# A change to a kernel

A Trainium2 kernel in Tile for eight cores. Each change is traced through the code before it is run; then its result is given, and at the end why.

## The inputs

From the reference program:

~~~python
D_MODEL = 1024
BATCH = 1
SEQ = 1024
DEPTH = 1
GM_WIDTH = D_MODEL
GM_GROUPS = 8
GM_GROUP_DIM = GM_WIDTH // GM_GROUPS
GM_CHUNK = 128
SSM_D_INNER = 2 * D_MODEL
SSM_HEAD_DIM = 64
SSM_HEADS = SSM_D_INNER // SSM_HEAD_DIM
SSM_GROUPS = 8
SSM_HEADS_PER_GROUP = SSM_HEADS // SSM_GROUPS
SSM_STATE = 128
SSM_CONV = 4
SSM_CHUNK = 128
SSM_CONV_DIM = SSM_D_INNER + 2 * SSM_GROUPS * SSM_STATE
N_BRANCH = 2
SPLITS = (
    GM_WIDTH,
    2 * GM_WIDTH,
    3 * GM_WIDTH,
    3 * GM_WIDTH + SSM_D_INNER,
    3 * GM_WIDTH + SSM_D_INNER + SSM_CONV_DIM,
    3 * GM_WIDTH + SSM_D_INNER + SSM_CONV_DIM + SSM_HEADS,
    3 * GM_WIDTH + SSM_D_INNER + SSM_CONV_DIM + SSM_HEADS + D_MODEL,
)
N_IN = 3 * GM_WIDTH + SSM_D_INNER + SSM_CONV_DIM + SSM_HEADS + N_BRANCH * D_MODEL
EPS = 1e-6
kernel_name = "hybrid_gmlp_ssd_gated_merge"
_drawn_inputs = setup_float32
def setup_float32(seed: int = 0) -> dict:
    key = jax.random.key(0)
    ks = jax.random.split(key, 24)
    nrm = jax.random.normal
    L, D = DEPTH, D_MODEL
    dt0 = jnp.exp(jax.random.uniform(ks[10], (L, SSM_HEADS), minval=np.log(1e-3), maxval=np.log(1e-1)))
    return {
        "x": nrm(ks[0], (BATCH, SEQ, D), jnp.float32),
        "c": nrm(ks[1], (BATCH, D), jnp.float32),
        "ada_w": nrm(ks[2], (L, D, 3 * D), jnp.float32) * D ** -0.5,
        "ada_b": 0.01 * nrm(ks[3], (L, 3 * D), jnp.float32),
        "norm_w": 1.0 + 0.1 * nrm(ks[4], (L, D), jnp.float32),
        "w_in": nrm(ks[5], (L, D, N_IN), jnp.float32) * D ** -0.5,
        "gm_ln_w": 1.0 + 0.1 * nrm(ks[6], (L, GM_WIDTH), jnp.float32),
        "gm_ln_b": 0.01 * nrm(ks[7], (L, GM_WIDTH), jnp.float32),
        "gm_ws": nrm(ks[8], (L, GM_GROUPS, GM_CHUNK, GM_CHUNK), jnp.float32) * GM_CHUNK ** -0.5,
        "gm_bs": 1.0 + 0.1 * nrm(ks[9], (L, GM_GROUPS, GM_CHUNK), jnp.float32),
        "conv_w": nrm(ks[11], (L, SSM_CONV, SSM_CONV_DIM), jnp.float32) * SSM_CONV ** -0.5,
        "conv_b": 0.01 * nrm(ks[12], (L, SSM_CONV_DIM), jnp.float32),
        "dt_bias": dt0 + jnp.log(-jnp.expm1(-dt0)),
        "a_log": jnp.log(jax.random.uniform(ks[13], (L, SSM_HEADS), minval=1.0, maxval=16.0)),
        "d_skip": 1.0 + 0.1 * nrm(ks[14], (L, SSM_HEADS), jnp.float32),
        "ssm_norm_w": 1.0 + 0.1 * nrm(ks[15], (L, SSM_D_INNER), jnp.float32),
        "w_proj_a": nrm(ks[16], (L, GM_WIDTH, D), jnp.float32) * GM_WIDTH ** -0.5,
        "w_proj_b": nrm(ks[17], (L, SSM_D_INNER, D), jnp.float32) * SSM_D_INNER ** -0.5,
        "w_out": nrm(ks[18], (L, D, D), jnp.float32) * D ** -0.5,
        "final_norm_w": 1.0 + 0.1 * nrm(ks[19], (D,), jnp.float32),
    }
def setup_float32(seed=0):
    import zlib
    import numpy as np
    out = dict(_drawn_inputs(seed))
    spreads = {}
    factors = {'ada_b': 5.493,
     'gm_ln_w': 3.422,
     'gm_ln_b': 39.527,
     'conv_b': 24.003,
     'd_skip': 20.294,
     'gm_bs': 2.72}
    for name, (base, spread) in spreads.items():
        noise = np.random.default_rng([zlib.crc32(name.encode()), seed]).standard_normal(out[name].shape)
        drawn = base * np.exp(spread * noise) if base else spread * noise
        out[name] = __import__('jax').numpy.asarray(drawn.astype(out[name].dtype))
    for name, factor in factors.items():
        out[name] = (out[name] * factor).astype(out[name].dtype)
    return out
def setup_inputs():
    return {k: jnp.asarray(v).astype(jnp.bfloat16) for k, v in setup_float32(0).items()}
~~~

## The kernel

This version passes the check below.

~~~python
import concourse.bass as bass
import concourse.tile as tile
from concourse import mybir
from concourse.libnrt import PhysicalAddress, get_dma_mask_from_physical, logical_to_physical_core_id
from concourse.masks import make_identity
A = mybir.AluOpType
F = mybir.ActivationFunctionType
bf = mybir.dt.bfloat16
f32 = mybir.dt.float32
def chip_core(arm, r):
    phys = logical_to_physical_core_id(arm.logical - arm.logical % 8 + r, arm.node_id_4)
    return PhysicalAddress.from_phys(phys, node_id=arm.node_id_4)
GRP = [list(range(8))]
R8 = ("core_a", "core_b", "hbm")
EPS = 1e-6
def input_shard_spec():
    return {
        "x": (None, R8, None),
        "gm_ln_w": (None, R8),
        "gm_ln_b": (None, R8),
        "gm_ws": (None, R8, None, None),
        "gm_bs": (None, R8, None),
        "dt_bias": (None, R8),
        "a_log": (None, R8),
        "d_skip": (None, R8),
        "ssm_norm_w": (None, R8),
    }
def kernel(tc, ins, outs):
    nc = tc.nc
    V, S, T, P = nc.vector, nc.scalar, nc.tensor, nc.gpsimd
    nc_allow = nc.allow_low_precision("bf16 operands, fp32 accumulation") if hasattr(nc, "allow_low_precision") else None
    x = ins["x"][0]
    w_in = ins["w_in"][0]
    out = outs[0][0]
    SY = nc.sync
    ET = mybir.EngineType
    ENG = {ET.PE, ET.Activation, ET.DVE, ET.Pool, ET.SP}
    def after(late, early, why):
        tc.add_manual_dep(late.ins, early.ins.name, mybir.DependencyInfo(mybir.DependencyClass.Sync, mybir.DependencyReason.DATA), reason=why)
    with tc.sbuf_pool(name="sb", bufs=1) as sb, tc.sbuf_pool(name="wk", bufs=2) as wk, tc.tile_pool(name="dr", bufs=1, space=bass.MemoryType.DRAM) as dr, tc.psum_pool(name="mmp", bufs=4) as mmp, tc.manual_schedule(engines=ENG):
        cn = sb.tile([8, 128], bf, name="cn")
        nw = sb.tile([8, 128], bf, name="nw")
        dtb = sb.tile([128, 3, 4], bf, name="dtb")
        xown = sb.tile([128, 1024], bf, name="xown")
        pid = SY.partition_id()
        S.dma_start(out=xown[:], in_=x)
        S.dma_start(out=cn[:], in_=ins["c"][0].rearrange("(k p) -> k p", p=128))
        S.dma_start(out=nw[:], in_=ins["norm_w"][0].rearrange("(k p) -> k p", p=128))
        S.dma_start(out=dtb[:, 1, :], in_=ins["a_log"][:].to_broadcast([128, 4]))
        w_v = w_in.rearrange("(k p) c -> p k c", p=128)
        ada_v = ins["ada_w"][0].rearrange("(k p) n -> p k n", p=128)
        ada = sb.tile([128, 8, 384], bf, name="ada", tag="ada")
        adab = sb.tile([1, 384], bf, name="adab")
        SY.dma_start(out=ada[:, :, 0:256], in_=ada_v[:, :, bass.ds(pid * 256, 256)])
        SY.dma_start(out=adab[:, 0:256], in_=ins["ada_b"][:, bass.ds(pid * 256, 256)])
        w_xbc = sb.tile([128, 8, 512], bf, name="w_xbc", tag="wx")
        def wload(tile_ap, base, mul):
            return SY.dma_start(out=tile_ap, in_=w_v[:, :, bass.ds(pid * mul + base, tile_ap.shape[-1])])
        wload(w_xbc[:, :, 384:512], 8192, 128)
        wload(w_xbc[:, :, 256:384], 7168, 128)
        w_tok = sb.tile([128, 8, 388], bf, name="w_tok")
        w_cm = sb.tile([128, 4, 8, 128], bf, name="w_cm")
        warm = sb.tile([128, 512], bf, name="warm")
        V.memset(warm[:], 0.0)
        ident = sb.tile([128, 128], bf, name="ident")
        make_identity(nc, ident[:])
        id8 = sb.tile([8, 8], f32, name="id8")
        make_identity(nc, id8[:])
        mhalf = sb.tile([128, 8], f32, name="mhalf")
        P.memset(mhalf[:], -0.5)
        xbc = sb.tile([128, 4, 3 + 1024], bf, name="xbc", tag="xbc")
        P.memset(xbc[:, :, 0:3], 0.0)
        ones = sb.tile([128, 128], bf, name="ones")
        P.memset(ones[:], 1.0)
        U = sb.tile([128, 128], bf, name="U")
        P.affine_select(out=U[:], in_=ones[:], pattern=[[1, 128]], compare_op=A.is_ge, fill=0.0, base=0, channel_multiplier=-1)
        L = sb.tile([128, 128], bf, name="L")
        P.affine_select(out=L[:], in_=ones[:], pattern=[[-1, 128]], compare_op=A.is_gt, fill=0.0, base=0, channel_multiplier=1)
        hT = sb.tile([128, 4, 8, 2, 128], bf, name="hT", tag="big2")
        hown = sb.tile([128, 4, 2, 128], bf, name="hown")
        def ht(k, lo, hi):
            return hT[:, k // 2, lo:hi, k % 2, :]
        cvo = sb.tile([128, 4, 1024], bf, name="cvo")
        szt = sb.tile([128, 8, 256], bf, name="szt")
        vg = sb.tile([128, 8, 128], bf, name="vg", tag="vg")
        gu = sb.tile([128, 1024], bf, name="gu", tag="gux")
        ug = sb.tile([128, 1024], bf, name="ug")
        SA = sb.tile([128, 8, 1, 128], bf, name="SA")
        S1 = sb.tile([128, 8, 2, 128], bf, name="S1")
        S2 = sb.tile([128, 8, 2, 128], bf, name="S2")
        def mm(shape=(128, 512), dt_=f32):
            return mmp.tile(list(shape), dt_, name="mm")
        def rsq_a(src, scale, bias, n):
            tmp = wk.tile([128, 8], f32, name="rsq")
            V.tensor_scalar(tmp[:, 0:n], src, scale, bias, A.mult, A.add)
            return tmp
        def rsq_b(dst, tmp, n):
            P.tensor_tensor(dst, tmp[:, 0:n], mhalf[:, 0:n], A.pow)
        def gather(dst, src, pat):
            with tc.collective(replica_groups=GRP, shared_outs=[dst], sems=1) as cc:
                inc = cc.remote_dma_broadcast_einops(dst, src, remote_sem=cc.sems[0], repeat=pat)
                cc.wait_inc(cc.sems[0], inc, acquire=[dst])
        def a2a(dst, src):
            with tc.collective(replica_groups=GRP, shared_outs=[dst], sems=1) as cc:
                inc = cc.remote_dma_broadcast_einops(dst.rearrange("p r a t -> p r (a t)"), src.rearrange("p r a t -> p r (a t)"), remote_sem=cc.sems[0], rearrange="R P S F -> S P R F")
                cc.wait_inc(cc.sems[0], inc, acquire=[dst])
        def warmup(n):
            ps = mm()
            for _ in range(n):
                T.matmul(ps[:], lhsT=warm[:, 0:128], rhs=warm[:], start=True, stop=True)
        mrow = sb.tile([1, 256], f32, name="mrow")
        mall = sb.tile([8, 256], f32, name="mall")
        ccm = tc.collective(replica_groups=GRP, shared_outs=[mall[:], hT[:]], sems=5)
        cc = ccm.__enter__()
        warmup(6)
        cnp = mm((128, 1024), bf)
        T.transpose(cnp[:, 0:8], cn[:], ident[0:8, 0:8])
        cs = sb.tile([128, 8], bf, name="cs")
        S.activation(cs[:], cnp[:, 0:8], F.Silu)
        aneg = sb.tile([128, 4], f32, name="aneg")
        S.activation(aneg[:], dtb[:, 1, :], F.Exp)
        ss = sb.tile([128, 1], f32, name="ss")
        rst = sb.tile([128, 1], f32, name="rst")
        junk = wk.tile([128, 1024], bf, name="junkd", bufs=1)
        V.scalar_tensor_tensor(junk[:], xown[:], 1.0, xown[:], A.mult, A.mult, accum_out=ss[:])
        rsq_b(rst[:], rsq_a(ss[:], 1.0 / 1024, EPS, 1), 1)
        xn = wk.tile([128, 1024], bf, name="xsn")
        V.tensor_scalar(xn[:], xown[:], rst[:], None, A.mult)
        warmup(3)
        mps = mm()
        for k in range(8):
            T.matmul(mps[0:1, 0:256], lhsT=cs[:, k:k + 1], rhs=ada[:, k, 0:256], start=(k == 0), stop=(k == 7))
        mr = V.tensor_tensor(mrow[:], mps[0:1, 0:256], adab[:, 0:256], A.add)
        inc = cc.remote_dma_broadcast_einops(mall[:], mrow[:], remote_sem=cc.sems[0], repeat="R p f -> S (R p) f")
        cc.wait_inc(cc.sems[0], inc, acquire=[mall[:]])
        pac = tc.psum_pool(name="pa", bufs=1)
        pa = pac.__enter__()
        nwp = pa.tile([128, 1024], bf, name="nwp")
        T.transpose(nwp[:, 0:8], nw[:], ident[0:8, 0:8])
        normw = sb.tile([128, 8], f32, name="normw")
        V.tensor_copy(normw[:], nwp[:, 0:8])
        xps = [pa.tile([128, 4, 128], bf, name=f"xps{q}") for q in range(2)]
        for k in range(8):
            T.transpose(xps[k % 2][:, k // 2, :], xn[:, k * 128:(k + 1) * 128], ident[:])
        warmup(3)
        mtp = pa.tile([128, 16], f32, name="mtp")
        for j in range(2):
            T.transpose(mtp[:, j:16:2], mall[:, j * 128:(j + 1) * 128], id8[:])
        warmup(10)
        amul = sb.tile([128, 8], f32, name="amul")
        shf = sb.tile([128, 8], f32, name="shf")
        V.scalar_tensor_tensor(amul[:], mtp[:, 8:16], 1.0, normw[:], A.add, A.mult)
        V.tensor_copy(shf[:], mtp[:, 0:8])
        incs = []
        for k in range(8):
            o, i = hown[:, k // 2, k % 2, :], xps[k % 2][:, k // 2, :]
            if k % 2:
                he = V.tensor_scalar(o, i, amul[:, k:k + 1], shf[:, k:k + 1], A.mult, A.add)
                p = k // 2
                incs.append(cc.remote_dma_broadcast_einops(hT[:, p].rearrange("p r a t -> p r (a t)"), hown[:, p].rearrange("p a t -> p (a t)"), remote_sem=cc.sems[1 + p], repeat="R p f -> S p R f"))
            else:
                S.activation(o, i, F.Identity, scale=amul[:, k:k + 1], bias=shf[:, k:k + 1])
        pre_silu = sb.tile([128, 1], f32, name="pre_silu")
        S.activation(pre_silu[:], mhalf[:, 0:1], F.Silu)
        cwb = sb.tile([128, 4, 5], bf, name="cwb")
        cw_v = ins["conv_w"][0].rearrange("t c -> c t")
        cb_v = ins["conv_b"][:].rearrange("o c -> c o")
        def cwload(i):
            base, mul = ((0, 256), (128, 256), (2048, 128), (3072, 128))[i]
            a = SY.dma_start(out=cwb[:, i, 0:4], in_=cw_v[bass.ds(pid * mul + base, 128), :])
            SY.dma_start(out=cwb[:, i, 4:5], in_=cb_v[bass.ds(pid * mul + base, 128), :])
            return a
        xs_v = w_v[:, :, bass.ds(pid * 256 + 5120, 256)]
        after(SY.dma_start(out=w_xbc[:, 0:4, 0:256], in_=xs_v[:, 0:4]), mr, "modulation row goes out first")
        after(cwload(3), he, "the normalized rows go out first")
        cwload(2)
        SY.dma_start(out=w_xbc[:, 4:8, 0:256], in_=xs_v[:, 4:8])
        cwload(0)
        cwload(1)
        wload(w_tok[:, :, 384:388], 9216, 4)
        wload(w_tok[:, :, 256:384], 1024, 128)
        wload(w_cm[:, 0], 0, 128)
        for i, n in ((0, "dt_bias"), (2, "d_skip")):
            SY.dma_start(out=dtb[:, i, :], in_=ins[n][:].to_broadcast([128, 4]))
        wload(w_cm[:, 1], 2048, 128)
        gws = sb.tile([128, 128], bf, name="gws")
        SY.dma_start(out=gws[:], in_=ins["gm_ws"][0, 0])
        gbs = sb.tile([2, 128], bf, name="gbs")
        P.memset(gbs[:], 0.0)
        SY.dma_start(out=gbs[0:1, :], in_=ins["gm_bs"][0])
        onb = sb.tile([2, 128], bf, name="onb")
        P.memset(onb[:], 1.0)
        SY.dma_start(out=onb[1:2, :], in_=ins["gm_ln_b"][:])
        sel = sb.tile([128, 2], bf, name="sel")
        P.memset(sel[:], 1.0)
        P.memset(sel[:, 0:1], 0.0)
        lnwb = sb.tile([128, 128], bf, name="lnwb")
        SY.dma_start(out=lnwb[:], in_=ins["gm_ln_w"][:].to_broadcast([128, 128]))
        wload(w_tok[:, :, 0:256], 3072, 256)
        wload(w_cm[:, 2], 9248, 128)
        wload(w_cm[:, 3], 10272, 128)
        SY.dma_start(out=ada[:, :, 256:384], in_=ada_v[:, :, bass.ds(pid * 128 + 2048, 128)])
        SY.dma_start(out=adab[:, 256:384], in_=ins["ada_b"][:, bass.ds(pid * 128 + 2048, 128)])
        snw = sb.tile([128, 2], bf, name="snw")
        SY.dma_start(out=snw[:], in_=ins["ssm_norm_w"][0].rearrange("(i p) -> p i", p=128))
        wpa = sb.tile([128, 8, 1024], bf, name="wpa")
        wpb = sb.tile([128, 16, 1024], bf, name="wpb")
        fnw = sb.tile([128, 1024], bf, name="fnw")
        def proj_cm(w_ap, h, ps, ks=range(8)):
            for k in ks:
                T.matmul(ps[:], lhsT=w_ap(k), rhs=ht(k, h * 4, h * 4 + 4), start=(k == 0), stop=(k == 7))
        def xbc_proj(i, h):
            ps = mm()
            proj_cm(lambda k: w_xbc[:, k, i * 128:(i + 1) * 128], h, ps)
            return ps
        def xbc_evac(i, h, ps):
            S.activation(xbc[:, i, 3 + h * 512:3 + (h + 1) * 512], ps[:], F.Identity)
        caccs = {}
        def conv(i, h, eng):
            o = h * 512
            out_ = cvo[:, i, o:o + 512]
            tap = lambda t: xbc[:, i, o + t:o + t + 512]
            if eng is P:
                acc = wk.tile([128, 512], bf, name="caccp")
                P.tensor_scalar(acc[:], tap(0), cwf[:, i, 0:1], cwf[:, i, 4:5], A.mult, A.add)
                for t in range(1, 4):
                    tm = wk.tile([128, 512], bf, name="ctmpp")
                    P.tensor_scalar(tm[:], tap(t), cwf[:, i, t:t + 1], 0.0, A.mult, A.add)
                    a2 = wk.tile([128, 512], bf, name="caccp")[:] if t < 3 else out_
                    P.tensor_tensor(a2, acc[:] if t == 1 else acc, tm[:], A.add)
                    acc = a2
                return
            c = [c0s.pop((i, h))] + [wk.tile([128, 512], bf, name=f"cv{t}", bufs=1) for t in (1, 2, 3)]
            V.tensor_scalar(c[1][:], tap(1), cwf[:, i, 1:2], None, A.mult)
            V.tensor_scalar(c[2][:], tap(2), cwf[:, i, 2:3], None, A.mult)
            V.tensor_tensor(c[1][:], c[1][:], c[0][:], A.add)
            V.tensor_scalar(c[3][:], tap(3), cwf[:, i, 3:4], None, A.mult)
            V.tensor_tensor(c[2][:], c[2][:], c[1][:], A.add)
            V.tensor_tensor(out_, c[3][:], c[2][:], A.add)
        c0s = {}
        def ctap(i, h):
            c0 = wk.tile([128, 512], bf, name="cv0", bufs=3)
            S.activation(c0[:], xbc[:, i, h * 512:h * 512 + 512], F.Identity, scale=cwf[:, i, 0:1], bias=cwf[:, i, 4:5])
            c0s[(i, h)] = c0
        def csilu(i, h):
            o = cvo[:, i, h * 512:(h + 1) * 512]
            S.activation(o, o, F.Silu)
        def v_proj(p):
            ps = mm((128, 2, 132))
            for q in range(2):
                c = p * 2 + q
                for k in range(8):
                    T.matmul(ps[:, q, :], lhsT=hT[:, k // 2, c, k % 2, :], rhs=w_tok[:, k, 256:388], start=(k == 0), stop=(k == 7))
            return ps
        def v_evac(p, ps):
            S.activation(vg[:, p * 2:p * 2 + 2, :], ps[:, :, 0:128], F.Identity)
            V.tensor_tensor(dt[:, p * 2:p * 2 + 2, :], ps[:, :, 128:132], dtb[:, 0, :].unsqueeze(1).to_broadcast([128, 2, 4]), A.add)
        dt = sb.tile([128, 8, 4], f32, name="dt")
        cwf = sb.tile([128, 4, 5], f32, name="cwf")
        def xbc_k(i, ps, ks):
            for k in ks:
                T.matmul(ps[:], lhsT=w_xbc[:, k, i * 128:(i + 1) * 128], rhs=ht(k, 0, 4), start=(k == 0), stop=(k == 7))
        def arrived(p):
            cc.wait_inc(cc.sems[1 + p], incs[p], acquire=[hT[:, p]])
        first = (3, 2, 0, 1)
        xp = {}
        for p in range(2):
            arrived(p)
            for i in first:
                if p == 0:
                    xp[i] = mm()
                xbc_k(i, xp[i], (p * 2, p * 2 + 1))
        arrived(2)
        arrived(3)
        ccm.__exit__(None, None, None)
        for i in first:
            xbc_k(i, xp[i], range(4, 8))
        P.tensor_copy(cwf[:, 2:4], cwb[:, 2:4])
        P.tensor_copy(cwf[:, 0:2], cwb[:, 0:2])
        xbc_evac(3, 0, xp[3])
        conv(3, 0, P)
        for i in (2, 0, 1):
            xbc_evac(i, 0, xp[i])
            ctap(i, 0)
            conv(i, 0, V)
        bsa = sb.tile([128, 8, 48], f32, name="bsa")
        gall = sb.tile([1, 8, 128], bf, name="gall")
        cbx = tc.collective(replica_groups=GRP, shared_outs=[bsa[:], gall[:]], sems=2)
        ccb = cbx.__enter__()
        pC = xbc_proj(3, 1)
        csilu(2, 0)
        csilu(0, 0)
        xbc_evac(3, 1, pC)
        conv(3, 1, P)
        pB = xbc_proj(2, 1)
        csilu(1, 0)
        xbc_evac(2, 1, pB)
        ctap(2, 1)
        conv(2, 1, V)
        p0 = xbc_proj(0, 1)
        csilu(3, 0)
        xbc_evac(0, 1, p0)
        ctap(0, 1)
        conv(0, 1, V)
        p1 = xbc_proj(1, 1)
        csilu(2, 1)
        xbc_evac(1, 1, p1)
        ctap(1, 1)
        conv(1, 1, V)
        csilu(0, 1)
        for p in range(4):
            vps = v_proj(p)
            v_evac(p, vps)
            if p == 1:
                csilu(1, 1)
        csilu(3, 1)
        pac.__exit__(None, None, None)
        wo = sb.tile([128, 8, 1024], bf, name="wo", tag="big1")
        wlist = [(dst, ins[src][0].rearrange("(k p) c -> p k c", p=128), i) for dst, src, n in ((wpa, "w_proj_a", 4), (wpb, "w_proj_b", 8), (wo, "w_out", 4)) for i in range(n)]
        def wbig(lo, hi):
            first = None
            for dst, v, i in wlist[lo:hi]:
                d = SY.dma_start(out=dst[:, i * 2:(i + 1) * 2, :], in_=v[:, i * 2:(i + 1) * 2, :])
                first = first or d
            return first
        wbig(0, 6)
        snf = sb.tile([128, 2], f32, name="snf")
        P.tensor_scalar(snf[:], snw[:], 0.5, 0.0, A.mult, A.add)
        dskc = sb.tile([128, 2], f32, name="dskc")
        P.tensor_copy(dskc[0:64, :], dtb[0:64, 2, 0:4:2])
        P.tensor_copy(dskc[64:128, :], dtb[64:128, 2, 1:4:2])
        dgd = sb.tile([128, 2, 128], bf, name="dgd")
        for i in range(2):
            P.tensor_scalar(dgd[:, i, :], ident[:], dskc[:, i:i + 1], 0.0, A.mult, A.add)
        adt = sb.tile([128, 8, 4], f32, name="adt")
        ahi = sb.tile([128, 8, 4], bf, name="ahi")
        alo = sb.tile([128, 8, 4], bf, name="alo")
        S.activation(dt[:], dt[:], F.Softplus)
        V.scalar_tensor_tensor(adt[:], dt[:], -1.0, aneg[:].unsqueeze(1).to_broadcast([128, 8, 4]), A.mult, A.mult)
        V.tensor_copy(ahi[:], adt[:])
        V.tensor_tensor(alo[:], adt[:], ahi[:], A.subtract)
        pu = []
        for h in range(2):
            pu.append(mm())
            proj_cm(lambda k: w_cm[:, 0, k, :], h, pu[h])
        S.activation(vg[:], vg[:], F.Gelu_apprx_tanh)
        bst = sb.tile([128, 8, 6], f32, name="bst")
        for h in range(2):
            S.activation(gu[:, h * 512:(h + 1) * 512], pu[h][:], F.Gelu_apprx_tanh)
        ecum = sb.tile([128, 3, 8, 4], f32, name="ecum")
        dte = sb.tile([128, 8, 4], bf, name="dte")
        pb_ = tc.psum_pool(name="pb", bufs=1)
        pb = pb_.__enter__()
        r4 = lambda ap: ap.rearrange("p (r q) -> p r q", r=4)
        st32 = sb.tile([128, 256], f32, name="st32")
        X = {}
        def f_gz(h):
            def go():
                psz = mm()
                proj_cm(lambda k: w_cm[:, 1, k, :], h, psz)
                thg = wk.tile([128, 512], bf, name="thg", tag="caccp")
                def ea():
                    S.activation(thg[:], psz[:], F.Tanh, scale=0.5)
                def ed():
                    sl = slice(h * 512, (h + 1) * 512)
                    gz = wk.tile([128, 512], bf, name="gz", tag="ctmpp")
                    V.scalar_tensor_tensor(gz[:], thg[:], 1.0, psz[:], A.add, A.mult)
                    V.tensor_tensor(ug[:, sl], gu[:, sl], gz[:], A.mult)
                return ea, ed
            return go
        def f_sz(p):
            def go():
                psz = mm((128, 2, 256))
                for q in range(2):
                    c = p * 2 + q
                    for k in range(8):
                        T.matmul(psz[:, q, :], lhsT=hT[:, k // 2, c, k % 2, :], rhs=w_tok[:, k, 0:256], start=(k == 0), stop=(k == 7))
                thz = wk.tile([128, 2, 256], bf, name="thg", tag="caccp")
                def ea():
                    S.activation(thz[:], psz[:], F.Tanh, scale=0.5)
                def ed():
                    V.scalar_tensor_tensor(szt[:, p * 2:p * 2 + 2, :], thz[:], 1.0, psz[:], A.add, A.mult)
                return ea, ed
            return go
        def f_gate(g, h, ks=range(8)):
            def go():
                ps = mm()
                proj_cm(lambda k: w_cm[:, 2 + g, k, :], h, ps, ks)
                X["gp"] = ps
                def ea():
                    S.activation(S1[:, h * 4:(h + 1) * 4, g, :], ps[:].rearrange("p (c t) -> p c t", t=128), F.Tanh, scale=0.5)
                return ea, None
            return go
        def pre(k):
            tk = slice(k * 128, (k + 1) * 128)
            tp = X["tb"]
            for i in (2, 0, 1):
                T.transpose(tp[:, i * 128:(i + 1) * 128], cvo[:, i, tk], ident[:])
            cbp = X["sm"][:, 256:384]
            T.matmul(cbp, lhsT=cvo[:, 2, tk], rhs=cvo[:, 3, tk], start=True, stop=True)
            X[k] = dict(tp=tp, cbp=cbp)
        def la(k):
            La = wk.tile([128, 4, 128], bf, name="La", bufs=4)
            P.tensor_tensor(La[:], L[:].unsqueeze(1).to_broadcast([128, 4, 128]), ahi[:, k, :].unsqueeze(2).to_broadcast([128, 4, 128]), A.mult)
            return La
        def dif(k, La):
            d = pb.tile([128, 4, 128], f32, name="dif", tag="dif")
            for r in range(4):
                T.matmul(d[:, r, :], lhsT=La[:, r, :], rhs=U[:], start=True, stop=True)
            X[k]["dif"] = d
        def send_pe(i2):
            tp2 = mm((128, 256), bf)
            for i in range(2):
                T.transpose(tp2[:, i * 128:(i + 1) * 128], X[i2]["yn"][:, i * 128:(i + 1) * 128], ident[:])
            X[i2]["tp2"] = tp2
        def send_ev(i2):
            for i in range(2):
                S.activation(S2[:, i2, i, :], X[i2]["tp2"][:, i * 128:(i + 1) * 128], F.Identity, scale=snf[:, i:i + 1])
        def norm(c):
            yn = wk.tile([128, 256], bf, name="yn", bufs=3)
            S.activation(yn[:], X[c]["yz"][:], F.Identity, scale=X[c]["ry"][:])
            X[c]["yn"] = yn
        def y_pe(j, bank="yp"):
            xj = X[j]
            tj = slice(j * 128, (j + 1) * 128)
            if j < 7:
                xj["csp"] = X["sm"][:, 0:256]
                T.matmul(xj["csp"], lhsT=xj["btk"][:], rhs=xj["xdd"][:].rearrange("p r q -> p (r q)"), start=True, stop=True)
            yp = pb.tile([128, 512], f32, name="yp", tag=bank)
            for i in range(2):
                T.matmul(yp[:, i * 128:(i + 1) * 128], lhsT=cvo[:, i, tj], rhs=dgd[:, i, :], start=(i == 0), stop=False, skip_group_check=True)
            for r in range(4):
                T.matmul(yp[:, r * 64:(r + 1) * 64], lhsT=xj["M"][:, r, :], rhs=xj["xd"][:, r, :], start=False, stop=(j == 0 and r == 3), skip_group_check=True)
            if j > 0:
                T.matmul(yp[:, 256:512], lhsT=cvo[:, 3, tj], rhs=X[j - 1]["stb"][:], start=False, stop=True, skip_group_check=True)
            xj["yp"] = yp
        def y_dve(j):
            yp = X[j]["yp"]
            yz = wk.tile([128, 256], bf, name="yz", bufs=3)
            X[j]["yz"] = yz
            if j == 0:
                return (lambda: None, lambda: None, lambda: V.tensor_tensor(yz[:], yp[:, 0:256], szt[:, j, :], A.mult))
            t1 = wk.tile([128, 256], f32, name="t1", bufs=1)
            t2 = wk.tile([128, 256], bf, name="t2", bufs=2)
            return (lambda: V.tensor_tensor(r4(t1[:]), r4(yp[:, 256:512]), ecum[:, 0, j, :].unsqueeze(2).to_broadcast([128, 4, 64]), A.mult),
                    lambda: V.tensor_tensor(t2[:], t1[:], yp[:, 0:256], A.add),
                    lambda: V.tensor_tensor(yz[:], t2[:], szt[:, j, :], A.mult))
        def y_sq(j):
            junk2 = wk.tile([128, 256], bf, name="junk2", bufs=1)
            sy = wk.tile([128, 1], f32, name="sy")
            S.activation(junk2[:], X[j]["yz"][:], F.Square, scale=0.5, accum_out=sy[:])
            X[j]["sy"] = sy
        def y_rs(j):
            tq = rsq_a(X[j]["sy"][:], 1.0 / 256, EPS, 1)
            ry = wk.tile([128, 1], f32, name="ry", bufs=3)
            rsq_b(ry[:], tq, 1)
            X[j]["ry"] = ry
        def decay(j):
            if 0 < j < 7:
                P.tensor_tensor(r4(st32[:]), r4(st32[:]), ecum[:, 2, j, :].unsqueeze(2).to_broadcast([128, 4, 64]), A.mult)
        def slot(k, filler, fev, extra_pe=None, extra_dve=None, late=False):
            j = k - 1
            La = X["La", k]
            X["sm"] = pb.tile([128, 384], f32, name="sm")
            X["tb"] = pb.tile([128, 384], bf, name="tb")
            pre(k)
            dif(k, La)
            if j >= 0:
                y_pe(j)
            if k >= 3:
                send_pe(k - 3)
            ev = filler() if filler else None
            if extra_pe:
                extra_pe()
            fa, fd = fev
            E = wk.tile([128, 4, 128], bf, name="E")
            S.activation(E[:], X[k]["dif"][:], F.Exp)
            fa()
            xd = wk.tile([128, 4, 64], bf, name="xd")
            V.tensor_tensor(xd[:], r4(X[k]["tp"][:, 0:256]), dt[:, k, :].unsqueeze(2).to_broadcast([128, 4, 64]), A.mult)
            X[k]["xd"] = xd
            btk = wk.tile([128, 128], bf, name="btk")
            V.tensor_copy(btk[:], X[k]["tp"][:, 256:384])
            X[k]["btk"] = btk
            if 0 <= j < 7:
                if j == 0:
                    V.tensor_copy(st32[:], X[j]["csp"])
                else:
                    V.tensor_tensor(st32[:], st32[:], X[j]["csp"], A.add)
                stb = wk.tile([128, 256], bf, name="stb")
                S.copy(stb[:], st32[:])
                X[j]["stb"] = stb
            xdd = wk.tile([128, 4, 64], bf, name="xdd")
            P.tensor_tensor(xdd[:], xd[:], dte[:, k, :].unsqueeze(2).to_broadcast([128, 4, 64]), A.mult)
            X[k]["xdd"] = xdd
            decay(j + 1)
            nla = {0: 3, 2: 4, 3: 5, 4: 6, 5: 7}.get(k)
            if nla:
                X["La", nla] = la(nla)
            ys = y_dve(j) if j >= 0 else [lambda: None] * 3
            cbm = wk.tile([128, 128], bf, name="cbm")
            M = wk.tile([128, 4, 128], bf, name="M")
            X[k]["M"] = M
            ys[0]()
            V.tensor_tensor(cbm[:], X[k]["cbp"], U[:], A.mult)
            ys[1]()
            V.tensor_tensor(M[:], E[:], cbm[:].unsqueeze(1).to_broadcast([128, 4, 128]), A.mult)
            ys[2]()
            if k >= 2:
                norm(k - 2)
            if k >= 3 and not late:
                send_ev(k - 3)
            if late:
                pass
            else:
                if j >= 0:
                    y_sq(j)
                if fd:
                    fd()
                if j >= 0:
                    y_rs(j)
            if extra_dve:
                extra_dve()
            return ev
        grow = sb.tile([1, 128], bf, name="grow")
        def gate_pe():
            X["gps"] = mm()
            for k in range(8):
                T.matmul(X["gps"][0:1, 0:128], lhsT=cs[:, k:k + 1], rhs=ada[:, k, 256:384], start=(k == 0), stop=(k == 7))
        X["La", 0] = la(0)
        X["La", 1] = la(1)
        X["La", 2] = la(2)
        gate_pe()
        e1 = f_gz(0)()
        cum = pb.tile([128, 3, 32], f32, name="sm")
        for q, m in enumerate((U, L, ones)):
            T.matmul(cum[:, q, :], lhsT=m[:], rhs=ahi[:].rearrange("p a b -> p (a b)"), start=True, stop=False)
            T.matmul(cum[:, q, :], lhsT=m[:], rhs=alo[:].rearrange("p a b -> p (a b)"), start=False, stop=True)
        S.activation(ecum[:].rearrange("p q a b -> p q (a b)"), cum[:], F.Exp)
        for c in range(8):
            V.bn_stats(bst[:, c, :], vg[:, c, :])
        V.tensor_tensor(grow[:], X["gps"][0:1, 0:128], adab[:, 256:384], A.add)
        V.tensor_scalar(grow[:], grow[:], 0.5, None, A.mult)
        inc = ccb.remote_dma_broadcast_einops(bsa[:], bst[:].rearrange("p a b -> p (a b)"), remote_sem=ccb.sems[0], repeat="R p f -> S p R f")
        inc2 = ccb.remote_dma_broadcast_einops(gall[:], grow[:], remote_sem=ccb.sems[1], repeat="R p f -> S p R f")
        ccb.wait_inc(ccb.sems[0], inc, acquire=[bsa[:]])
        ccb.wait_inc(ccb.sems[1], inc2, acquire=[gall[:]])
        cbx.__exit__(None, None, None)
        gateb = sb.tile([128, 1024], bf, name="gateb")
        gdr = dr.tile([1, 1024], bf, name="gdr")
        V.tensor_copy(dte[:], ecum[:, 1])
        e2 = f_sz(0)()
        e1[0]()
        e1[1]()
        WT = sb.tile([128, 128], bf, name="WT")
        gbh = sb.tile([2, 128], bf, name="gbh")
        mv = sb.tile([128, 8, 2], f32, name="mv")
        rv = sb.tile([128, 8], f32, name="rv")
        nmr = sb.tile([128, 8], f32, name="nmr")
        vn = sb.tile([128, 8, 128], bf, name="vn")
        spp = {}
        def tpw():
            X["tpw"] = mm((128, 1024), bf)
            T.transpose(X["tpw"][:, 0:128], gws[:], ident[:])
        def ln_a():
            for c in range(8):
                X["ba", c] = V.bn_aggr(mv[:, c, :], bsa[:, :, c * 6:(c + 1) * 6])
            X["tv"] = rsq_a(mv[:, :, 1], 1.0, EPS, 8)
        def ln_r():
            rsq_b(rv[:], X["tv"], 8)
        def ln_w():
            V.scalar_tensor_tensor(WT[:], X["tpw"][:, 0:128], 0.5, U[:], A.mult, A.mult)
        def ln_n():
            V.scalar_tensor_tensor(nmr[:], mv[:, :, 0], -1.0, rv[:], A.mult, A.mult)
        def ln_b(cd, ca):
            for c in cd:
                V.tensor_scalar(vn[:, c, :], vg[:, c, :], mv[:, c, 0:1], rv[:, c:c + 1], A.subtract, A.mult)
            for c in ca:
                S.activation(vn[:, c, :], vg[:, c, :], F.Identity, scale=rv[:, c:c + 1], bias=nmr[:, c:c + 1])
        def wsum():
            X["ws"] = mm((2, 128))
            T.matmul(X["ws"][:], lhsT=sel[:], rhs=WT[:], start=True, stop=True)
        def ln_g():
            V.scalar_tensor_tensor(gbh[:], gbs[:], 0.5, X["ws"][:], A.mult, A.add)
        def ln_c(h):
            hs = slice(h * 4, h * 4 + 4)
            V.tensor_tensor(vn[:, hs, :], vn[:, hs, :], lnwb[:].unsqueeze(1).to_broadcast([128, 4, 128]), A.mult)
        def spatial_pe(h):
            ps = mm()
            T.matmul(ps[:], lhsT=onb[:], rhs=gbh[:].unsqueeze(1).to_broadcast([2, 4, 128]), start=True, stop=False, skip_group_check=True)
            for q in range(4):
                T.matmul(ps[:, q * 128:(q + 1) * 128], lhsT=vn[:, h * 4 + q, :], rhs=WT[:], start=False, stop=(q == 3), skip_group_check=True)
            spp[h] = ps
        def spatial_a(h):
            sp = wk.tile([128, 512], bf, name="cv1", bufs=1)
            S.copy(sp[:], spp[h][:])
            spp[h] = sp
        def spatial_p(h):
            P.tensor_tensor(SA[:, h * 4:(h + 1) * 4, 0, :], spp[h][:].rearrange("p (c t) -> p c t", t=128), ug[:, h * 512:(h + 1) * 512].rearrange("p (c t) -> p c t", t=128), A.mult)
        def spatial_ev(h):
            V.tensor_tensor(SA[:, h * 4:(h + 1) * 4, 0, :], spp[h][:].rearrange("p (c t) -> p c t", t=128), ug[:, h * 512:(h + 1) * 512].rearrange("p (c t) -> p c t", t=128), A.mult)
        RA = sb.tile([128, 8, 1, 128], bf, name="RA")
        R1 = sb.tile([128, 8, 2, 128], bf, name="R1", tag="ada")
        R2 = sb.tile([128, 8, 2, 128], bf, name="R2", tag="xbc")
        mg = sb.tile([128, 8, 128], bf, name="mg", tag="vg")
        def projA(half, js=range(4), pA=None):
            pA = pA or mm((128, 4, 128))
            for jj in js:
                j = half * 4 + jj
                for q in range(8):
                    T.matmul(pA[:, jj, :], lhsT=wpa[:, q, j * 128:(j + 1) * 128], rhs=RA[:, q, 0, :], start=(q == 0), stop=(q == 7))
            return pA
        mas = {}
        def projA_ev(half, pA):
            ma = wk.tile([128, 4, 128], f32, name="ma", tag="xsn")
            V.scalar_tensor_tensor(ma[:], R1[:, half * 4:half * 4 + 4, 0, :], 1.0, pA[:], A.add, A.mult)
            mas[half] = ma
        def seq(*fs):
            def go():
                for f in fs:
                    f()
            return go
        def fl(f, *a):
            return lambda: f(*a)
        ev = slot(0, f_gz(1), e2, extra_pe=tpw, extra_dve=ln_a)
        after(wbig(6, 16), X["ba", 0], "the statistics go out first")
        SY.dma_start(out=fnw[:], in_=ins["final_norm_w"][:].unsqueeze(0).to_broadcast([128, 1024]))
        SY.dma_start(out=gdr[:], in_=gall[:].rearrange("o r f -> o (r f)"))
        SY.dma_start(out=gateb[:], in_=gdr[:].to_broadcast([128, 1024]))
        ev = slot(1, f_sz(1), ev, extra_dve=seq(ln_w, ln_r))
        ev = slot(2, f_gate(0, 0), ev, extra_pe=wsum, extra_dve=seq(ln_n, fl(ln_b, (0,), (1,))))
        ev = slot(3, f_sz(2), ev, extra_dve=seq(ln_g, fl(ln_b, (2, 3, 4), (5,)), fl(ln_c, 0)))
        ev = slot(4, f_gate(0, 1), ev, extra_pe=fl(spatial_pe, 0), extra_dve=seq(fl(ln_b, (6,), (7,)), fl(ln_c, 1), fl(spatial_ev, 0)))
        ev = slot(5, f_sz(3), ev, extra_pe=fl(spatial_pe, 1), extra_dve=fl(spatial_a, 1))
        szed = ev[1]
        ev = slot(6, f_gate(1, 0, range(4)), ev, late=True, extra_dve=seq(fl(spatial_p, 1), fl(a2a, RA[:], SA[:])))
        X["sm"] = pb.tile([128, 384], f32, name="sm")
        X["tb"] = pb.tile([128, 384], bf, name="tb")
        pre(7)
        dif(7, X["La", 7])
        y_pe(6)
        send_pe(4)
        proj_cm(lambda k: w_cm[:, 3, k, :], 0, X["gp"], range(4, 8))
        E = wk.tile([128, 4, 128], bf, name="E")
        S.activation(E[:], X[7]["dif"][:], F.Exp)
        xd = wk.tile([128, 4, 64], bf, name="xd")
        V.tensor_tensor(xd[:], r4(X[7]["tp"][:, 0:256]), dt[:, 7, :].unsqueeze(2).to_broadcast([128, 4, 64]), A.mult)
        X[7]["xd"] = xd
        cbm = wk.tile([128, 128], bf, name="cbm")
        V.tensor_tensor(cbm[:], X[7]["cbp"], U[:], A.mult)
        V.tensor_tensor(st32[:], st32[:], X[6]["csp"], A.add)
        M = wk.tile([128, 4, 128], bf, name="M")
        X[7]["M"] = M
        V.tensor_tensor(M[:], E[:], cbm[:].unsqueeze(1).to_broadcast([128, 4, 128]), A.mult)
        y_sq(5)
        stb = wk.tile([128, 256], bf, name="stb")
        S.copy(stb[:], st32[:])
        X[6]["stb"] = stb
        send_ev(3)
        y6 = y_dve(6)
        y6[0]()
        y_rs(5)
        szed()
        y6[1]()
        y_pe(7, "dif")
        evl = f_gate(1, 1)()
        y7 = y_dve(7)
        y7[0]()
        y7[1]()
        norm(5)
        send_pe(5)
        pA = {}
        pA[0] = projA(0)
        y7[2]()
        y6[2]()
        cc2 = tc.collective(replica_groups=GRP, shared_outs=[R2[:]], sems=1)
        cx2 = cc2.__enter__()
        sy2 = sb.tile([128, 2], f32, name="sy2")
        ry2 = sb.tile([128, 2], f32, name="ry2")
        send_ev(4)
        ev[0]()
        junk2 = wk.tile([128, 256], bf, name="junk2", bufs=1)
        S.activation(junk2[:], X[7]["yz"][:], F.Square, scale=0.5, accum_out=sy2[:, 1:2])
        junk4 = wk.tile([128, 256], bf, name="t2")
        V.scalar_tensor_tensor(junk4[:], X[6]["yz"][:], 0.25, X[6]["yz"][:], A.mult, A.mult, accum_out=sy2[:, 0:1])
        rsq_b(ry2[:], rsq_a(sy2[:], 1.0 / 256, EPS, 2), 2)
        send_ev(5)
        for j, eng in ((6, S), (7, V)):
            yn = wk.tile([128, 256], bf, name="yn", bufs=3)
            if j == 6:
                S.activation(yn[:], X[j]["yz"][:], F.Identity, scale=ry2[:, 0:1])
            else:
                V.tensor_scalar(yn[:], X[j]["yz"][:], ry2[:, 1:2], None, A.mult)
            X[j]["yn"] = yn
        send_pe(6)
        send_pe(7)
        send_ev(6)
        for i in range(2):
            V.tensor_scalar(S2[:, 7, i, :], X[7]["tp2"][:, i * 128:(i + 1) * 128], snf[:, i:i + 1], None, A.mult)
        inc = cx2.remote_dma_broadcast_einops(R2[:].rearrange("p r a t -> p r (a t)"), S2[:].rearrange("p r a t -> p r (a t)"), remote_sem=cx2.sems[0], rearrange="R P S F -> S P R F")
        cx2.wait_inc(cx2.sems[0], inc, acquire=[R2[:]])
        cc2.__exit__(None, None, None)
        evl[0]()
        rt = sb.tile([128, 1], f32, name="rt")
        S.activation(rt[:], mhalf[:, 0:1], F.Sqrt, scale=-1.0)
        pA[1] = projA(1)
        for k in range(8):
            V.tensor_tensor(wo[:, k, :], wo[:, k, :], gateb[:], A.mult)
        a2a(R1[:], S1[:])
        projA_ev(0, pA[0])
        projA_ev(1, pA[1])
        pb_.__exit__(None, None, None)
        poc = tc.psum_pool(name="po", bufs=1)
        po = poc.__enter__()
        xf = sb.tile([128, 1024], bf, name="xf", tag="gux")
        so = sb.tile([128, 5], f32, name="so")
        for qt in range(4):
            pB = mm((128, 2, 128))
            for jj in range(2):
                j = qt * 2 + jj
                for q in range(16):
                    T.matmul(pB[:, jj, :], lhsT=wpb[:, q, j * 128:(j + 1) * 128], rhs=R2[:, q // 2, q % 2, :], start=(q == 0), stop=(q == 15))
            mb = wk.tile([128, 2, 128], f32, name="mb", tag="cv0", bufs=3)
            V.scalar_tensor_tensor(mb[:], R1[:, qt * 2:qt * 2 + 2, 1, :], 1.0, pB[:], A.add, A.mult)
            V.tensor_tensor(mg[:, qt * 2:qt * 2 + 2, :], mas[qt // 2][:, qt % 2 * 2:qt % 2 * 2 + 2, :], mb[:], A.add)
        fall = sb.tile([128, 8, 1024], bf, name="fall", tag="big2")
        ccm = tc.collective(replica_groups=GRP, shared_outs=[fall[:]], sems=8)
        cc = ccm.__enter__()
        cuts = (0, 256, 512, 768, 896, 1024)
        pos = [po.tile([128, 256], f32, name=f"pos{n}") for n in range(4)] + [mm((128, 128))]
        def wout(n, ks):
            for k in ks:
                T.matmul(pos[n][:, 0:cuts[n + 1] - cuts[n]], lhsT=mg[:, k, :], rhs=wo[:, k, cuts[n]:cuts[n + 1]], start=False, stop=(k == 7), skip_group_check=True)
        def wres(n):
            T.matmul(pos[n][:, 0:cuts[n + 1] - cuts[n]], lhsT=ident[:], rhs=xown[:, cuts[n]:cuts[n + 1]], start=True, stop=False, skip_group_check=True)
        s3 = sb.tile([128, 1], f32, name="s3")
        def wsq(n):
            w = cuts[n + 1] - cuts[n]
            junk3 = wk.tile([128, 256], bf, name="junk3", tag="junk2", bufs=1)
            S.activation(junk3[:, 0:w], pos[n][:, 0:w], F.Square, accum_out=so[:, n:n + 1])
        def wxf(n):
            V.tensor_tensor(xf[:, cuts[n]:cuts[n + 1]], pos[n][:, 0:cuts[n + 1] - cuts[n]], fnw[:, cuts[n]:cuts[n + 1]], A.mult)
        for n in range(5):
            wres(n)
        for ks in (range(0, 6), range(6, 8)):
            for n in range(2):
                wout(n, ks)
        for n in range(2, 5):
            wout(n, range(8))
        for n in range(4):
            wsq(n)
            wxf(n)
        wsq(4)
        V.tensor_reduce(out=s3[:], in_=so[:, 0:4], axis=mybir.AxisListType.X, op=A.add)
        V.tensor_scalar(s3[:], s3[:], 1024 * EPS, 1.0 / 1024, A.add, A.mult)
        S.activation(rt[:], so[:, 4:5], F.Sqrt, scale=1.0 / 1024, bias=s3[:])
        wxf(4)
        ro = sb.tile([128, 1], f32, name="ro")
        V.reciprocal(ro[:], rt[:])
        fin = [sb.tile([128, 512], bf, name=f"fin{h}") for h in range(2)]
        for h in range(2):
            V.tensor_scalar(fin[h][:], xf[:, h * 512:(h + 1) * 512], ro[:], None, A.mult)
        parts = ((1,), (2, 3), (4, 5), (6, 7))
        for arm in tc.SwitchCoreId([ET.Pool, ET.SP, ET.Activation]):
            rank = arm.logical % 8
            root = chip_core(arm, 0)
            if rank:
                g = [rank in p for p in parts].index(True)
                for h in range(2):
                    cc.remote_dma(fall[:, rank, h * 512:(h + 1) * 512], fin[h][:], remote_sem=cc.sems[h * 4 + g], pid=root.pnc, routing_id=root.rid, dma_engine_mask=get_dma_mask_from_physical(arm.pa.phys, root.phys))
            else:
                for h, eng in ((0, SY), (1, S)):
                    eng.dma_start(out=out[0:128, h * 512:(h + 1) * 512], in_=fin[h][:])
                cc.wait_entry_barrier(synchronizes=[fall[:]])
                for h, eng in ((0, SY), (1, S)):
                    for g, p in enumerate(parts):
                        n = sum(get_dma_mask_from_physical(chip_core(arm, r).phys, root.phys).bit_count() for r in p)
                        blk = fall[:, p[0]:p[-1] + 1, h * 512:(h + 1) * 512]
                        cc.wait_inc(cc.sems[h * 4 + g], n, acquire=[blk])
                        eng.dma_start(out=out[p[0] * 128:(p[-1] + 1) * 128, h * 512:(h + 1) * 512].rearrange("(r p) f -> p r f", p=128), in_=blk)
        ccm.__exit__(None, None, None)
        poc.__exit__(None, None, None)
~~~

## The check

Each version is built for the chip and then run in the instruction-level simulator with its race detector on. The run must end, and the outputs must be finite and agree with the reference within bounds. A version can fail by a data race, a semaphore race, a deadlock, NaN or inf, wrong values, a read of memory that it has not written, or a refusal by the build. The simulator fills memory that was never written with NaN and refuses most reads of bytes that still belong to an earlier tile. Tile gives a tile its slot at its first write; tiles of one tag take their slots in the order in which the code first writes them, while other ready work may be reordered; a deadlock over slots is found when the kernel is built.

## Change 1, to the kernel above

~~~diff
--- before.py
+++ after.py
@@ -90,11 +90,10 @@
         S2 = sb.tile([128, 8, 2, 128], bf, name="S2")
         def mm(shape=(128, 512), dt_=f32):
             return mmp.tile(list(shape), dt_, name="mm")
-        def rsq_a(src, scale, bias, n):
+        def rsq(dst, src):
+            n = src.shape[-1]
             tmp = wk.tile([128, 8], f32, name="rsq")
-            V.tensor_scalar(tmp[:, 0:n], src, scale, bias, A.mult, A.add)
-            return tmp
-        def rsq_b(dst, tmp, n):
+            P.tensor_scalar(tmp[:, 0:n], src, EPS, 0.0, A.add, A.add)
             P.tensor_tensor(dst, tmp[:, 0:n], mhalf[:, 0:n], A.pow)
         def gather(dst, src, pat):
             with tc.collective(replica_groups=GRP, shared_outs=[dst], sems=1) as cc:
@@ -122,8 +121,8 @@
         ss = sb.tile([128, 1], f32, name="ss")
         rst = sb.tile([128, 1], f32, name="rst")
         junk = wk.tile([128, 1024], bf, name="junkd", bufs=1)
-        V.scalar_tensor_tensor(junk[:], xown[:], 1.0, xown[:], A.mult, A.mult, accum_out=ss[:])
-        rsq_b(rst[:], rsq_a(ss[:], 1.0 / 1024, EPS, 1), 1)
+        V.scalar_tensor_tensor(junk[:], xown[:], 1.0 / 1024, xown[:], A.mult, A.mult, accum_out=ss[:])
+        rsq(rst[:], ss[:])
         xn = wk.tile([128, 1024], bf, name="xsn")
         V.tensor_scalar(xn[:], xown[:], rst[:], None, A.mult)
         warmup(3)
@@ -442,18 +441,18 @@
                 return (lambda: None, lambda: None, lambda: V.tensor_tensor(yz[:], yp[:, 0:256], szt[:, j, :], A.mult))
             t1 = wk.tile([128, 256], f32, name="t1", bufs=1)
             t2 = wk.tile([128, 256], bf, name="t2", bufs=2)
+            X[j]["t2"] = t2
             return (lambda: V.tensor_tensor(r4(t1[:]), r4(yp[:, 256:512]), ecum[:, 0, j, :].unsqueeze(2).to_broadcast([128, 4, 64]), A.mult),
                     lambda: V.tensor_tensor(t2[:], t1[:], yp[:, 0:256], A.add),
                     lambda: V.tensor_tensor(yz[:], t2[:], szt[:, j, :], A.mult))
         def y_sq(j):
             junk2 = wk.tile([128, 256], bf, name="junk2", bufs=1)
             sy = wk.tile([128, 1], f32, name="sy")
-            S.activation(junk2[:], X[j]["yz"][:], F.Square, scale=0.5, accum_out=sy[:])
+            S.activation(junk2[:], X[j]["yz"][:], F.Square, scale=0.5 / 16, accum_out=sy[:])
             X[j]["sy"] = sy
         def y_rs(j):
-            tq = rsq_a(X[j]["sy"][:], 1.0 / 256, EPS, 1)
             ry = wk.tile([128, 1], f32, name="ry", bufs=3)
-            rsq_b(ry[:], tq, 1)
+            rsq(ry[:], X[j]["sy"][:])
             X[j]["ry"] = ry
         def decay(j):
             if 0 < j < 7:
@@ -565,9 +564,8 @@
         def ln_a():
             for c in range(8):
                 X["ba", c] = V.bn_aggr(mv[:, c, :], bsa[:, :, c * 6:(c + 1) * 6])
-            X["tv"] = rsq_a(mv[:, :, 1], 1.0, EPS, 8)
         def ln_r():
-            rsq_b(rv[:], X["tv"], 8)
+            rsq(rv[:], mv[:, :, 1])
         def ln_w():
             V.scalar_tensor_tensor(WT[:], X["tpw"][:, 0:128], 0.5, U[:], A.mult, A.mult)
         def ln_n():
@@ -603,11 +601,11 @@
         R1 = sb.tile([128, 8, 2, 128], bf, name="R1", tag="ada")
         R2 = sb.tile([128, 8, 2, 128], bf, name="R2", tag="xbc")
         mg = sb.tile([128, 8, 128], bf, name="mg", tag="vg")
-        def projA(half, js=range(4), pA=None):
+        def projA(half, pA=None, lo=0, hi=32):
             pA = pA or mm((128, 4, 128))
-            for jj in js:
+            for jj in range(4):
                 j = half * 4 + jj
-                for q in range(8):
+                for q in range(max(0, lo - jj * 8), min(8, hi - jj * 8)):
                     T.matmul(pA[:, jj, :], lhsT=wpa[:, q, j * 128:(j + 1) * 128], rhs=RA[:, q, 0, :], start=(q == 0), stop=(q == 7))
             return pA
         mas = {}
@@ -658,6 +656,7 @@
         X[6]["stb"] = stb
         send_ev(3)
         y6 = y_dve(6)
+        yz6, t26 = X[6]["yz"], X[6]["t2"]
         y6[0]()
         y_rs(5)
         szed()
@@ -670,27 +669,24 @@
         norm(5)
         send_pe(5)
         pA = {}
-        pA[0] = projA(0)
+        pA[0] = projA(0, hi=26)
+        X[6]["yz"] = yz6
+        P.tensor_tensor(yz6[:], t26[:], szt[:, 6, :], A.mult)
         y7[2]()
-        y6[2]()
         cc2 = tc.collective(replica_groups=GRP, shared_outs=[R2[:]], sems=1)
         cx2 = cc2.__enter__()
         sy2 = sb.tile([128, 2], f32, name="sy2")
         ry2 = sb.tile([128, 2], f32, name="ry2")
-        send_ev(4)
+        for j in (6, 7):
+            junk2 = wk.tile([128, 256], bf, name="junk2", bufs=1)
+            S.activation(junk2[:], X[j]["yz"][:], F.Square, scale=0.5 / 16, accum_out=sy2[:, j - 6:j - 5])
+        rsq(ry2[:], sy2[:])
         ev[0]()
-        junk2 = wk.tile([128, 256], bf, name="junk2", bufs=1)
-        S.activation(junk2[:], X[7]["yz"][:], F.Square, scale=0.5, accum_out=sy2[:, 1:2])
-        junk4 = wk.tile([128, 256], bf, name="t2")
-        V.scalar_tensor_tensor(junk4[:], X[6]["yz"][:], 0.25, X[6]["yz"][:], A.mult, A.mult, accum_out=sy2[:, 0:1])
-        rsq_b(ry2[:], rsq_a(sy2[:], 1.0 / 256, EPS, 2), 2)
         send_ev(5)
-        for j, eng in ((6, S), (7, V)):
+        evl[0]()
+        for j in (6, 7):
             yn = wk.tile([128, 256], bf, name="yn", bufs=3)
-            if j == 6:
-                S.activation(yn[:], X[j]["yz"][:], F.Identity, scale=ry2[:, 0:1])
-            else:
-                V.tensor_scalar(yn[:], X[j]["yz"][:], ry2[:, 1:2], None, A.mult)
+            V.tensor_scalar(yn[:], X[j]["yz"][:], ry2[:, j - 6:j - 5], None, A.mult)
             X[j]["yn"] = yn
         send_pe(6)
         send_pe(7)
@@ -700,9 +696,9 @@
         inc = cx2.remote_dma_broadcast_einops(R2[:].rearrange("p r a t -> p r (a t)"), S2[:].rearrange("p r a t -> p r (a t)"), remote_sem=cx2.sems[0], rearrange="R P S F -> S P R F")
         cx2.wait_inc(cx2.sems[0], inc, acquire=[R2[:]])
         cc2.__exit__(None, None, None)
-        evl[0]()
         rt = sb.tile([128, 1], f32, name="rt")
         S.activation(rt[:], mhalf[:, 0:1], F.Sqrt, scale=-1.0)
+        projA(0, pA[0], lo=26)
         pA[1] = projA(1)
         for k in range(8):
             V.tensor_tensor(wo[:, k, :], wo[:, k, :], gateb[:], A.mult)
~~~

### Trace

1. The diff, in order.
 - `rsq_a`/`rsq_b` become `rsq(dst, src)`. Both halves run on Pool, with a `wk` tile of tag "rsq" (2 slots), and the scale is gone.
 - The input norm moves `1.0 / 1024` into the V square sum feeding `ss`.
 - `y_dve` stores `X[j]["t2"]`; `y_sq` uses scale `0.5 / 16`; `y_rs` calls `rsq`.
 - `ln_a` loses its affine; `ln_r` calls `rsq(rv[:], mv[:, :, 1])`.
 - `projA` gets `lo`/`hi` over 32 matmuls.
 - The tail keeps `yz6, t26`.
 - The closing block: `projA(0, hi=26)`; Pool writes `yz6`; `y6[2]()` goes; `send_ev(4)` goes; both squares run on S in a loop; `junk4` goes; `evl[0]()` moves up; both `yn` are made on V.
 - After the exchange, `projA(0, pA[0], lo=26)` is added.

2. Arithmetic of `rsq`. Is each scale kept? `ss` now holds sum(x·x)/1024, and EPS is added by Pool. `y_sq` squares (yz·0.5/16), which is 0.25·yz²/256. The old form was 0.25·yz² times 1/256 afterwards, so the two are equal. For `sy2`, the old column 0 used 0.25·yz² and column 1 used Square with scale 0.5; both now use `0.5 / 16`, again equal. `mv[:, :, 1]` needed scale 1.0. Values agree in all four uses.

3. Legality of `rsq`. Are the operands allowed on Pool? `ss`, `sy`, `mv`, `sy2` and `tmp` are all `sb` or `wk` tiles in SBUF, fp32. None is in PSUM, which the Trainium skill forbids to GpSimd. `src.shape[-1]` gives 1, 1, 8 and 2; `tmp` has 8 columns and `mhalf` has 8. The two Pool instructions touch the same partitions on the same columns, so each Q7 core reads only its own partitions, and Tile tracks the dependence on `tmp`. Closed.

4. `ln_r` in slot 1. Are the statistics written by then? `ln_a` runs as `extra_dve` of slot 0 and writes `mv` for c = 0..7; `ln_r` is in slot 1's `extra_dve`. `X["tv"]` is no longer read anywhere. `rv` is first read by `ln_n` in slot 2. Closed.

5. `projA` split. First call, lo=0, hi=26: jj=0, 1 and 2 take range(0, 8), as min(8, 26), min(8, 18) and min(8, 10) are all 8. jj=3 takes range(0, min(8, 2)), so q=0 and 1. Second call, lo=26, hi=32: jj=0 is range(26, 8), empty; jj=1 is range(18, 8), empty; jj=2 is range(10, 8), empty; jj=3 is range(2, 8). Total 26 + 6 = 32, each once, with `start` at q=0 and `stop` at q=7.

6. Does anything disturb the open jj=3 group? Between its two parts PE issues `send_pe(6)` and `send_pe(7)`, which write other `mm` tiles. A `[128, 4, 128]` fp32 tile is 2 KiB, one whole bank, and two live tiles do not share a bank. By the Trainium skill's PSUM page a `first_mm` clears bits only in its own bank × quadrants. The bits of jj=3's columns remain set, so q=2..7 add. `pA[0]` is read only by `projA_ev(0, pA[0])`, after the second part. Closed.

7. `mm` slots at the tail, 4 of them. First-write order: tp2(3), gate(1,0), tp2(4), gate(1,1), tp2(5), pA0, tp2(6), tp2(7), pA1. pA0 does not wait for gate(1,0)'s slot, as tp2(4)'s release depends on its transposes alone; tp2(6) takes gate(1,0)'s slot, freed by `ev[0]()` on S. On S, `ev[0]()` now follows the two Squares, which need `yz6` (Pool) and `yz7` (V). `yz7` needs `y_pe(7)`, issued on PE before `projA`. No cycle. tp2(7) takes tp2(5)'s slot, freed by `send_ev(5)` before it on S; gate(1,1)'s slot is freed by `evl[0]()`, which now stands before the `yn` loop and reads only PE results already issued. Leaving it after the exchange would have been the risk; the move is in the safe direction. pA1 takes a slot whose readers stand earlier in the code.

8. `yz6` on Pool. `t26` is written by `y6[1]()`, and `szt[:, 6, :]` by `szed()`, both earlier in the code. `y6[2]` is now uncalled, and its replacement computes the same product from SBUF operands. "yz" has 3 slots; first-write order becomes yz6, yz7, as in their `tile()` order. The slots they want belonged to yz3 and yz4, whose `norm` and `y_sq` are already issued. "t2" loses `junk4`, so pressure falls. Closed.

9. `yn` on V: `ry2[:, j - 6:j - 5]` is columns 0 and 1, both written by `rsq(ry2[:], sy2[:])`; `sy2[:, j - 6:j - 5]` is likewise filled in both columns by the loop. "yn" has 3 slots: yn7 reuses yn4's, read by `send_pe(4)` long before. Closed.

10. Removed `send_ev(4)`. Which blocks of `S2` are still written? `send_ev(i2)` writes `S2[:, i2, i, :]`. In `slot`, `if k >= 3 and not late: send_ev(k - 3)` gives k=3→0, k=4→1, k=5→2. Slot 6 has `late=True`, so its `send_pe(3)` has no partner there; `send_ev(3)` after `X[6]["stb"] = stb` supplies block 3. Block 4: `send_pe(4)` fills `X[4]["tp2"]` in the hand-written seventh slot. Its only evacuation was the deleted line between `cx2 = cc2.__enter__()` and `ev[0]()`.

11. Is block 4 written elsewhere after the change? The added lines are `yz6, t26`, the Pool product, the Square loop, `rsq`, `evl[0]()`, the V `yn` and the `projA` remainder. None writes `S2`. Remaining writers are `send_ev(5)`, `send_ev(6)` and the V loop on `S2[:, 7, i, :]`. So blocks 0, 1, 2, 3, 5, 6 and 7 are written; block 4 (256 bf16 columns on 128 partitions) is not. `S2` is its own tag in a `bufs=1` pool, so no earlier tile of that tag left data there.

12. Who reads it? `cx2.remote_dma_broadcast_einops(R2[:]..., S2[:]..., rearrange="R P S F -> S P R F")` sends all of `S2`, block 4 to core 4. The source is unwritten memory, on every core and every schedule. On core 4, every `R2` block would be affected, and then the `wpb` matmuls and the output rows 512 to 639. The tp2(4) PSUM tile loses its reader, which causes no wait: its release depends on the transposes alone.

13. Weighing. The scale folding, Pool operands, split accumulation and slot order all close. The missing evacuation of block 4 is certain. The first instruction to meet it is the exchange reading `S2`, before any NaN could reach an output. The forecast is a read of never-written memory; NaN downstream would be the same fault seen later.

Verdict before the run: it reads memory that it has not written, or goes out of bounds (chance of passing: 3 in 100).

### Result

The version read memory that it had not written, or went out of bounds.

~~~text
concourse.bass_interp.WorkerFailure: Worker process crashed during simulation: 4 (exit code 1), 5 (exit code 1), 7 (exit code 1), 8 (exit code 1)
Worker 4 raised RuntimeError: Attempt to read data for sbuf tensor S2_157 (id: 32) accessed memory that's uninitialized
(The other workers' errors are in this exception's `raised`, and on stderr.)
~~~

## Trying a fix

Steps 10 to 12 found this fault: `S2_157` is the tile `S2`, whose block 4 lost its only writer with `send_ev(4)`. The message names neither instruction nor block. The call must return before the exchange and before `send_pe(6)` reuses a `mm` slot.

~~~diff
--- before.py
+++ after.py
@@ -678,4 +678,5 @@
         sy2 = sb.tile([128, 2], f32, name="sy2")
         ry2 = sb.tile([128, 2], f32, name="ry2")
+        send_ev(4)
         for j in (6, 7):
             junk2 = wk.tile([128, 256], bf, name="junk2", bufs=1)
~~~

`send_ev(4)` stands where it stood before, so all eight blocks of `S2` are written before the exchange. It reads `tp2` of block 4, which PE filled right after `y_pe(6)`, and frees that `mm` slot for `projA(0, hi=26)`; it waits for nothing later. The remaining risk is a hidden second fault in the moved squares, `evl[0]()` or the split `projA`. Their slot order and PSUM bits close, so this weighs little. Chance of passing: 90 in 100.

The patched version passed the check.

The run confirms that restoring the writer cures the fault; the patched version was not run on a chip. It adds no order that the kernel lacked and gives up nothing of the change but the deletion. "before `send_pe(6)` reuses a `mm` slot" is too strict as a rule for the place of the line: by the code, and not run, the call may also stand after `send_pe(6)`, ahead of `send_ev(6)`, as `ev[0]()` stands after `projA(0)`. No run tested the other hunks alone.

## Why change 1 failed

Every block of an exchange's source needs a writer, because the push reads the whole tile. Blocks 0 to 2 are evacuated inside `slot`; with `late=True` the hand-written tail has to evacuate the rest. Before the change its `send_ev(4)` line did that for block 4. A chip would be harmed too (not run): whatever SBUF held there would go to the core that receives block 4 and enter its R2 matmuls.

The trace in hindsight. Steps 10 to 12 decided it. One false remark is in step 7: "Leaving it after the exchange would have been the risk". The passing kernel has `evl[0]()` there with the same first-write order in `mm`, and tp2(7) takes tp2(5)'s slot there, not gate(1,1)'s. `cx2.wait_inc` holds no engine, so ScalarE reaches `evl[0]()` after `send_ev(6)`, and neither needs `R2`. The recounts of 26 + 6 = 32 matmuls and of seven written blocks hold. The patched version passes, so the split accumulation, Pool `rsq` and slot order stand in the simulator.

To carry over. When a change moves or removes lines in the hand-written tail of a software pipeline, list the writer of every block of the exchange's source buffer and check that each index still has one, most of all where a `late` slot has handed its evacuation to the tail.
